# A change to a kernel

A Trainium2 kernel in raw Bass. Each change is traced through the code before it is run; then its result is given, and at the end why.

## The inputs

From the reference program:

~~~python
D_MODEL = 1024
BATCH = 1
SEQ = 256
DEPTH = 1
PLE_DIM = 256
N_DIFF_HEADS = 8
DIFF_HEAD_DIM = 64
DIFF_V_DIM = 2 * DIFF_HEAD_DIM
N_RET_HEADS = 4
RET_KEY_DIM = 128
RET_VAL_DIM = 2 * RET_KEY_DIM
D_FF = 4 * D_MODEL
Q_BLOCK = 128
RET_CHUNK = 128
EPS = 1e-6
DIFF_QK_W = N_DIFF_HEADS * 2 * DIFF_HEAD_DIM
DIFF_V_W = N_DIFF_HEADS * DIFF_V_DIM
RET_QK_W = N_RET_HEADS * RET_KEY_DIM
RET_V_W = N_RET_HEADS * RET_VAL_DIM
IN_SPLITS = (DIFF_QK_W, DIFF_QK_W, DIFF_V_W,
             RET_QK_W, RET_QK_W, RET_V_W, RET_V_W,
             D_MODEL, D_MODEL)
D_IN = sum(IN_SPLITS)
D_MIX = D_MODEL
MLA_HEADS = 8
MLA_NOPE = 64
MLA_ROPE = 32
MLA_V = 64
MLA_Q_RANK = 384
MLA_KV_RANK = 256
ROPE_BASE = 10000.0
MOBA_HEADS = 8
MOBA_HEAD_DIM = 64
MOBA_BLOCK = 256
MOBA_TOPK = 3
D_FF_2 = 2816
FFN_RES = 0.5
NEG_INF = -1e30
IN_SPLITS_2 = (MLA_Q_RANK, MLA_KV_RANK, MLA_ROPE,
             MOBA_HEADS * MOBA_HEAD_DIM, MOBA_HEADS * MOBA_HEAD_DIM, MOBA_HEADS * MOBA_HEAD_DIM)
def setup_inputs(seed=0):
    out = dict(first_inputs(seed))
    for name, value in second_inputs(seed + 1).items():
        if name != "x":
            out[name + "_2"] = value
    return out
def setup_inputs(seed=0):
    import zlib
    import numpy as np
    out = dict(_drawn_inputs(seed))
    spreads = {}
    factors = {'g_mix': 2.747,
     'lam_k1': 4.012,
     'lam_q2': 4.191,
     'g_diff_sub': 6.138,
     'g_ret_sub': 8.0,
     'g_mlp': 3.106,
     'g_ple': 200.0,
     'ffn1_norm_2': 6.52,
     'mix_norm_2': 6.453,
     'mla_q_norm_2': 8.0,
     'mla_kv_norm_2': 8.0,
     'ffn2_norm_2': 7.572,
     'final_norm_2': 20.45}
    for name, (base, spread) in spreads.items():
        noise = np.random.default_rng([zlib.crc32(name.encode()), seed]).standard_normal(out[name].shape)
        drawn = base * np.exp(spread * noise) if base else spread * noise
        out[name] = __import__('jax').numpy.asarray(drawn.astype(out[name].dtype))
    for name, factor in factors.items():
        out[name] = (out[name] * factor).astype(out[name].dtype)
    return out
~~~

## The kernel

This version passes the check below. Parts that the changes do not touch are left out, as marked.

~~~python
import math
from contextlib import ExitStack
import numpy as np
import concourse.bass as bass
from concourse import mybir
P = 128
D, TB, SEQ = 1024, 2, 256
KT = D // P
EPS = 1e-6
BIG = 1e30
RAW_SLOTS, HI_SLOTS = 6, 4
UNIT = 2048
HALF = 512
# ... lines 14 to 16 left out
DH, DHD = 8, 64
# ... lines 18 to 20 left out
IN_CB = 16
# ... lines 22 to 24 left out
MH, NOPE, ROPE, MV = 8, 64, 32, 64
QR, KVR = 384, 256
# ... lines 27 to 30 left out
U0, _n = {}, 0
for _name, _count in UNITS:
    U0[_name] = _n
# ... lines 34 to 38 left out
CB_IN2, CB_UQ, CB_UKV = IN_CB, IN_CB + len(IN2), IN_CB + len(IN2) + 2
# ... lines 40 to 46 left out
def unit_width(u):
# ... lines 48 to 51 left out
    if U0["uq"] <= u < U0["ukv"]:
        return 3 * QR
    return UNIT
def work_batches():
# ... lines 56 to 62 stand in the diff
            order += [("rv", k - 12)]
    order += [("ya", 0, 1)]
    order += [("ya", 1, h) for h in range(2)]
    order += [("yr", tb, h) for tb in range(TB) for h in range(2)]
    order += [("m", tb, h) for tb in range(TB) for h in range(2)]
    order += [("mlp", tb, h) for tb in range(TB) for h in range(2)]
    order += [("p",)]
# ... lines 70 to 76 stand in the diff
            order += [(kind + "v", j)]
    order += [("ffn2", tb, h) for tb in range(TB) for h in range(2)]
    return {name: n for n, name in enumerate(order)}
def score_maps():
    order = [("d", 0, 0), ("d", 0, 1)]
    for k in range(6, IN_CB):
        if k - 5 < DH:
            order += [("d", k - 5, 0), ("d", k - 5, 1)]
        if 11 <= k < 15:
            order += [("r", k - 11)]
    order += [("b", h) for h in range(BH)] + [("l", h) for h in range(MH)]
    return {name: n for n, name in enumerate(order)}
WB, SM = work_batches(), score_maps()
# ... lines 90 to 95 left out
SOFT = {("d", h, c): 2 * h + c for h in range(DH) for c in range(2)}
SOFT.update({("b", h): 2 * DH + h for h in range(BH)})
SOFT.update({("l", h): 2 * DH + BH + h for h in range(MH)})
SPLIT, LOW, _n, _m = {}, {}, 0, 0
for _name in WB:
    if _name[0] in COLUMN:
        SPLIT[_name], LOW[_name] = _n, _m
        _n, _m = _n + BLOCKS, _m + BLOCKS - 1
    elif _name[0] in ("p", "ya", "m", "ff", "f1", "f2", "cq", "ckv"):
        SPLIT[_name] = _n
# ... lines 106 to 112 stand in the diff
    return 2.0 ** (-8.0 * (h + 1) / 8)
def two_blocks(nc, x_d, p_d, g_mix, w_in, lam_q1, lam_k1, lam_q2, lam_k2, g_diff, g_ret, w_bd, w_br, w_out,
               g_mlp, w_ff1, w_ff2, g_ple, w_pg, w_pl, g_fin1, pos_d, g_ffn1, w_g1, w_u1, w_d1, g_mix2,
# ... lines 116 to 121 left out
    def sb(name, shape, dt=f32, where=None):
        size = (2 if dt == bf16 else 4) * int(np.prod(shape[1:]))
# ... lines 124 to 127 left out
        return nc.alloc_sbuf_tensor_at(name, shape, dt, offset=where)
# ... lines 129 to 176 left out
    L, aT0, aT1, bias0, bias1 = lay(named["hB_hi"], ("L", [P, 4, 384]), ("aT0", [P, 384]), ("aT1", [P, 384]),
                                    ("bias0", [P, 384]), ("bias1", [P, 384]))
    decay0, decay1 = lay(named["bias1"] + 4 * 384, ("decay0", [P, 384]), ("decay1", [P, 384]))
    aT, bias, decay, sT = [aT0, aT1], [bias0, bias1], [decay0, decay1], [sT0, sT1]
    fT0, fT1, act_r, act_f, pl_s, sg, pT0, pT1, p_sb, gain_mid, fE0, fE1 = lay(
# ... lines 182 to 188 left out
    (mq_tm, mk_tm, mv, mqT, mkT, cq, ckv, q_tm, k_tm, v_tm, qT, kT, pos_k, posdist, kr) = lay(
        arena, ("mq_tm", [P, TB, 512]), ("mk_tm", [P, TB, 512]), ("mv", [P, TB, 512]), ("mqT", [P, 4, SEQ]),
        ("mkT", [P, 4, SEQ]), ("cq", [P, TB, QR]), ("ckv", [P, TB, KVR + ROPE]),
        ("q_tm", [P, TB, MH, MQ]), ("k_tm", [P, TB, MH, MQ]), ("v_tm", [P, TB, MH, MV]),
        ("qT", [MQ, MH, SEQ]), ("kT", [MQ, MH, SEQ]), ("pos_k", [P, SEQ]), ("posdist", [P, 384]),
        ("kr", [P, TB, ROPE]))
# ... lines 195 to 204 left out
    bank = [ctx.enter_context(nc.psum_tensor(f"bank{i}", [P, HALF], f32)) for i in range(8)]
# ... lines 206 to 209 left out
    work = lambda name: bank[6 + WB[name] % 2]
# ... lines 211 to 213 left out
    def sem(name):
        sems[name] = ctx.enter_context(nc.semaphore(name))
        return sems[name]
# ... lines 217 to 222 left out
    lo_ready = sem("lo_ready")
# ... lines 224 to 236 left out
    work_done = sem("work_done")
    work_out = [sem("work_out0"), sem("work_out1")]
    split_hi = sem("split_hi")
    proj_done, proj_out = sem("proj_done"), sem("proj_out")
# ... lines 241 to 243 left out
    act_turned, turned_hi, turned_lo = sem("act_turned"), sem("turned_hi"), sem("turned_lo")
    up_done, act_ready, up_out = sem("up_done"), sem("act_ready"), sem("up_out")
# ... lines 246 to 252 stand in the diff
    yr_src = sem("yr_src")
    lam_prod, lam_exp = sem("lam_prod"), sem("lam_exp")
    pl_done, pl_out, pg_sig = sem("pl_done"), sem("pl_out"), sem("pg_sig")
    csq, c_src = sem("csq"), sem("c_src")
    pos_ready, ang_ready, trig_ready = sem("pos_ready"), sem("ang_ready"), sem("trig_ready")
    rot_ready, kr_ready = sem("rot_ready"), sem("kr_ready")
# ... lines 259 to 264 stand in the diff
    x_gain, mean_part, mean_ready, scaled = (sem(n) for n in ("x_gain", "mean_part", "mean_ready", "scaled"))
    out_done = sem("out_done")
    def unit_view(buf, n, cols):
        return buf[:, 0:n * cols].rearrange("p (t n) -> p t n", n=cols)
    block = ctx.enter_context(nc.Block())
    @block.sync
    def _(sp):
        def load(u, pieces, turns=0):
            if u >= RAW_SLOTS:
                sp.wait_ge(unit_used, u - RAW_SLOTS + 1 + 12 * turns)
            for dst, w in pieces:
                sp.dma_start(dst, w).then_inc(raw_in[u % RAW_SLOTS], 16)
        def narrow(u, w, kt0, n, c0, cols, turns=0):
# ... lines 278 to 306 left out
        for cb in range(IN_CB):
# ... lines 308 to 329 left out
        def gated(u, w_g, w_u, w_d):
# ... lines 331 to 333 left out
            def step(i, r=0, turns=0):
# ... lines 335 to 345 left out
        for n, (c0, cols) in enumerate(IN2):
# ... lines 347 to 380 left out
    def _(pe):
# ... lines 382 to 387 left out
        def products(outs, h, kt0, n, tb, u, cols, first, last, du=0, t0=0, operand=None):
            if u > 1:
                pe.wait_ge(lo_ready, u + 1 + du)
            for t in range(t0, n):
# ... lines 392 to 395 left out
                elif u < 2:
                    pe.wait_ge(lo_ready, u + 1)
# ... lines 398 to 402 left out
        def work_free(n, dw=0):
            if n >= 2:
                pe.wait_ge(work_out[n % 2], n // 2 + dw)
        def turn(name, blocks, dw=0):
            work_free(WB[name], dw)
            col = 0
            for blk in blocks:
                rows, cols = blk.shape[0], blk.shape[-1]
                mm = pe.transpose(work(name)[0:cols, col:col + rows], blk, ident)
                col += rows
            mm.then_inc(work_done, 1)
        def turned(name, dw=0):
            n = WB[name]
            pe.wait_ge(work_out[n % 2], n // 2 + 1 + dw)
# ... lines 417 to 421 left out
        def turn_rows(name, buf, tb, halves=range(2)):
            for h in halves:
# ... lines 424 to 429 left out
                turn((name, tb, h), [buf[:, tb, (4 * h + j) * P:(4 * h + j + 1) * P] for j in range(4)])
        def src_turn(name, tb):
            turn_rows(name, x if name in X_SUM else src, tb)
        def narrow_block(out, name, u, tb, cols, middle=None):
# ... lines 434 to 450 left out
        def apply_weights(name, a, v, cols):
            b = work(name)
            work_free(WB[name])
# ... lines 454 to 466 stand in the diff
                pe.wait_ge(qk_turned, len(BY_VEC))
            pe.wait_ge(score_out, SM["r", h] - 1)
# ... lines 469 to 472 left out
        def ret_out(h):
            pe.wait_ge(score_out, SM["r", h] + 1)
            pe.wait_ge(proj_out, copies(10))
            apply_weights(("rv", h), sT[h % 2], [vr[:, tb, h * RV:(h + 1) * RV] for tb in range(TB)], RV)
        def mix_turn(tb, half):
            pe.wait_ge(x_in[2 * tb + half], 16)
            turn(("mix", tb, half), [x[:, tb, (4 * half + j) * P:(4 * half + j + 1) * P] for j in range(4)])
        def gain_turn(n):
            pe.transpose(bank[4][:, 32 * n:32 * n + 32], g_rows[n][0:32, :], ident[0:32, 0:32]).then_inc(g_turned, 1)
        def first_products(t0, t1):
            out = proj(0, 0)[:, :]
            for t in range(t0, t1):
# ... lines 485 to 496 left out
                else:
                    pe.wait_ge(lo_ready, 1)
# ... lines 499 to 507 left out
        for cb in range(IN_CB):
            u = U0["in"] + 2 * cb
            if cb >= 2:
                pe.wait_ge(proj_out, copies(cb - 1))
            if cb == 0:
                sums = [[proj(0, tb)[:, :]] for tb in range(TB)]
                pe.wait_ge(x_in[0], 16)
                for n in range(BLOCKS):
                    mm = pe.transpose(first_bank(n), x[:, 0, n * P:(n + 1) * P], ident)
                    if n % 2:
                        mm.then_inc(work_done if n > 1 else first_turned, 1)
# ... lines 519 to 541 left out
                gain_turn(2)
            if cb == 5:
                pe.wait_ge(g_ready, 2)
# ... lines 545 to 551 stand in the diff
                    ret_scores(cb - 11)
                diff_out(cb - 6)
            if cb >= 12:
# ... lines 555 to 563 left out
        def square_product(name, h, u0, operand, before=None, steps=()):
            steps = dict(steps)
            for tb in range(TB):
                acc_free(name, tb)
                for j in range(4):
                    if j % 2 == 0 and operand not in COLUMN:
                        turned((operand, tb, j // 2))
# ... lines 571 to 582 left out
        pe.wait_ge(proj_out, copies(IN_CB))
# ... lines 584 to 589 left out
        def ff_up0(u0, norm):
            out = [up(0, 0)[:, :]]
            products(out, hA, 0, 4, 0, u0, HALF, True, False, operand=norm)
            turn_rows(norm, x, 1, (0,))
            products(out, hA, 4, 2, 0, u0 + 1, HALF, False, False, operand=norm)
# ... lines 595 to 604 stand in the diff
                    if j == 0 and i == 1:
                        acc_free(name, 1)
                    if j == 0 and i > 2:
                        pe.wait_ge(up_out, 2 * steps - 1 + tb + 2 * di)
# ... lines 609 to 615 left out
        turn(("p",), [p_sb[:, tb, k * P:(k + 1) * P] for k in range(2) for tb in range(TB)])
        def relu_up(i):
            u = U0["ff"] + (2 if i == 1 else 4 * (i - 1))
            for j in range(2):
                for tb in range(TB):
                    if j == 0 and i == 1:
                        acc_free("ff", 1)
                    if j == 0 and i > 2:
                        pe.wait_ge(up_out, 2 * (i - 1) + tb + 1)
# ... lines 625 to 628 left out
        def relu_down(i, tb, j):
            pe.wait_ge(f_ready, i + 1)
            if i == j == 0:
                acc_free("ff", tb)
                pe.wait_ge(up_out, 2 + 2 * tb)
# ... lines 634 to 644 left out
        pe.wait_ge(up_out, 2 * (last + 1))
# ... lines 646 to 652 left out
        for tb in range(TB):
# ... lines 654 to 664 left out
        def gated(name, norm, base):
            u, n = U0[name], FF2 // SUB
            ff_up0(u, norm)
            def down(v, i, tb, r=0, first=False, last=False):
                pe.wait_ge(turned_lo, TURNED[name] + i + 1 + 4 * r)
                return products([acc(tb, c)[:, :] for c in range(2)], fT, 2 * (i % 2), 2, tb, v, D, first, last,
                                12 * r)
            def step(i, r=0):
                v = u + 4 + 3 * (i - 2)
                ff_up(name, v, i, base + i, 12 * r, 4 * r)
                for tb in range(TB):
                    if i == 2:
                        acc_free(name, tb)
                        pe.wait_ge(up_out, 2 * base + 2 + 2 * tb)
# ... lines 679 to 692 left out
            else:
                pe.wait_ge(turned_lo, TURNED[name] + n)
                pe.wait_ge(lo_ready, v + 2)
# ... lines 696 to 705 left out
        def head_scores(kind, h):
            if kind == "b":
                half = slice(h % 2 * BD, h % 2 * BD + BD)
                scores(("b", h), mqT[half], mkT[half], h // 2)
            else:
                scores(("l", h), qT, kT, h)
        def pair(kind, j, beside, between=None):
            if between:
                between()
# ... lines 715 to 717 left out
            for h in (2 * j, 2 * j + 1):
                m = SOFT[kind, h]
                pe.wait_ge(a_ready, m - 2 * DH + 1)
                turn((kind + "a", h), [L[:, m % 4, b * P:(b + 1) * P] for b in range(3)])
            beside()
            name = (kind + "v", j)
            b = work(name)
            work_free(WB[name])
            for h in (2 * j, 2 * j + 1):
                turned((kind + "a", h))
                v = [mv[:, tb, h * BD:(h + 1) * BD] if kind == "b" else v_tm[:, tb, h, :] for tb in range(TB)]
                a, y = aT[h % 2], b[h % 2 * BD:(h % 2 + 1) * BD]
# ... lines 730 to 747 stand in the diff
                pe.wait_ge(proj_out, copies(cb - 1))
            if n == 0:
                pe.wait_ge(acc_out, 2 * ACC["f1"] + 1)
# ... lines 751 to 754 left out
            else:
                for j in range(2):
                    for tb in range(TB):
# ... lines 758 to 762 left out
                        if (n, j, tb) in between:
                            between[n, j, tb]()
        def queries(n):
            cb = CB_UQ + n
            pe.wait_ge(proj_out, copies(cb - 1))
            for tb in range(TB):
                turned(("cq", tb))
                mm = products([proj(cb, tb)[:, 0:QR]], cT, 0, 3, tb, U0["uq"] + n, QR, True, True)
                mm.then_inc(unit_used if tb else proj_done, 1)
        def keys_values(tb):
            pe.wait_ge(proj_out, copies(CB_UKV))
# ... lines 774 to 777 left out
        def turn_heads(buf, pairs=range(MH // 2)):
            for j in pairs:
                for n, (h, tb) in enumerate((h, tb) for h in (2 * j, 2 * j + 1) for tb in range(TB)):
                    mm = pe.transpose(bank[j][0:MQ, n * P:(n + 1) * P], buf[:, tb, h, :], ident)
                mm.then_inc(heads_done, 1)
        def turn_queries():
            pe.wait_ge(rot_ready, 2)
            pe.wait_ge(proj_out, copies(CB_UKV) + 2)
# ... lines 786 to 795 left out
        def output(n, tb, t0=0, t1=2):
            if n == 0:
                pe.wait_ge(proj_out, copies(CB_UKV) + 1 + tb)
            pe.wait_ge(cat_ready, n + 1)
            return products([acc(tb, c)[:, :] for c in range(2)], hA, 2 * O2_ROWS[n], t1, tb, U0["o2"] + n, D,
                            n == 0, n == 3 and t1 == 2, t0=t0)
        def output_step(n, tb):
# ... lines 803 to 810 stand in the diff
        queries(1)
        pe.wait_ge(proj_out, copies(CB_IN2 + 5))
# ... lines 813 to 833 left out
    def _(act):
# ... lines 835 to 844 left out
        def split(name, di=0):
            act.wait_ge(work_done, WB[name] + 1 + 2 * di)
            (dst, _), b = rows_of(name)
            if name[0] not in COLUMN:
                act.activation(dst, b, ACT.Copy).then_inc(split_hi, 1)
# ... lines 850 to 852 left out
            for n in range(BLOCKS):
                act.activation(dst[:, n, :], b[:, n, :], ACT.Copy, scale=g_col[:, c0 + n:c0 + n + 1]).then_inc(split_hi, 1)
# ... lines 855 to 878 left out
        def proj_copy(cb):
            dst = [(qk_tm[cb % 2], 0)] * 4 + [(va, 0), (va, HALF)] + [(qk_tm[cb % 2], 0)] * 2
# ... lines 881 to 883 left out
            buf, c0 = dst[cb]
            for tb in range(TB):
                proj_ready(cb, tb, U0["in"] + 2 * cb + 1)
                f = ACT.Sigmoid if cb > 12 else ACT.Copy
                act.activation(buf[:, tb, c0:c0 + HALF], proj(cb, tb)[:, :], f, scale=inv_rms("mix", tb))\
                   .then_inc(proj_out, 1)
# ... lines 890 to 895 left out
        def weights_copy(name, h):
            n = WB[name, h]
            act.wait_ge(work_done, n + 1)
            act.activation(aT[h % 2][:, :], work((name, h))[:, 0:384], ACT.Copy).then_inc(work_out[n % 2], 1)
        def diff_y(h):
            n = WB["v", h]
            act.wait_ge(work_done, n + 1)
# ... lines 903 to 905 left out
            y.then_inc(work_out[n % 2], 1)
        def ret_y(h):
            n = WB["rv", h]
            act.wait_ge(work_done, n + 1)
            act.activation(yr[:, :, h * RV:(h + 1) * RV], work(("rv", h))[:, :].rearrange("p (t n) -> p t n", n=RV),
                           ACT.Copy).then_inc(work_out[n % 2], 1)
# ... lines 912 to 921 left out
        def first_split(n):
# ... lines 923 to 925 left out
            else:
                act.wait_ge(work_done, 1)
# ... lines 928 to 940 left out
        hi(2)
        squares("mix", 0)
# ... lines 943 to 950 stand in the diff
                act.activation(ga[:, :, 0:HALF], ga[:, :, 0:HALF], ACT.Sigmoid).then_inc(gates_ready, 1)
            if k == IN_CB:
                split(("ya", 0, 0))
            if step >= 0:
                proj_copy(step)
            if k < IN_CB:
                hi(2 * k + 3)
            if 6 <= step < 14:
                diff_y(step - 6)
            if step >= 12:
                ret_y(step - 12)
            if k == IN_CB:
                split(("ya", 0, 1))
            if step == 5:
                act.wait_ge(lam_prod, 2)
                act.activation(lam_s[:, 2:4], lam_s[:, 0:2], ACT.Exp).then_inc(lam_exp, 1)
            if 5 <= step < 13:
                for c in range(2):
                    exps(SOFT["d", step - 5, c], SM["d", step - 5, c])
# ... lines 970 to 991 left out
        def step_ready(i, tb, last_unit, di=0, du=0):
            if tb == 0:
                act.wait_ge(up_done, i + 1 + di)
# ... lines 995 to 1009 left out
        for tb in range(TB):
# ... lines 1011 to 1062 left out
        def gated(name, norm, base):
            u, n = U0[name], FF2 // SUB
            def silu(i, tb, r=0):
                step_ready(base + i, tb, u + (1, 3)[i] if i < 2 else u + 3 * i - 1, 4 * r, 12 * r)
                act.activation(act_r[:, tb, 0:SUB], up(tb, i)[:, 0:SUB], ACT.Silu, scale=inv_rms(norm, tb))\
                   .then_inc(act_ready, 1)
            def turned_split(i, r=0):
                act.wait_ge(act_turned, TURNED[name] + i + 1 + 4 * r)
                act.activation(fT[0][:, 2 * (i % 2):2 * (i % 2) + 2, :], act_T[:, :, :], ACT.Copy).then_inc(turned_hi, 1)
# ... lines 1072 to 1075 left out
            turned_split(0)
            hi(u + 6)
            silu(1, 0)
            silu(1, 1)
            def step(i, r=0):
                v = u + 4 + 3 * (i - 2)
# ... lines 1082 to 1091 stand in the diff
                    step(i, r)
            hi(u + 33)
            act.wait_ge(unit_used, u + 31)
            turned_split(n - 1)
            hi(u + 34)
        gated("f1", "ffn1", DFF // HALF)
        def in2_copy(n):
            buf, cols = [(cq, QR), (ckv, KVR + ROPE), (mq_tm, 512), (mk_tm, 512), (mv, 512)][n]
            for tb in range(TB):
                proj_ready(CB_IN2 + n, tb, U0["in2"] + 2 * n + 1)
                act.activation(buf[:, tb, :], proj(CB_IN2 + n, tb)[:, 0:cols], ACT.Copy, scale=inv_rms("mix2", tb))\
                   .then_inc(proj_out, 1)
        def cat_split(n):
            b = WB[("l" if n < 2 else "b") + "v", 2 * (n % 2) + 1]
            for k in (b - 3, b):
                act.wait_ge(work_out[k % 2], k // 2 + 1)
            act.activation(hA[0][:, 2 * n:2 * n + 2, :], yT[:, 2 * n:2 * n + 2, :], ACT.Copy).then_inc(cat_hi, 1)
        def pair(kind, j, last):
            weights_copy(kind + "a", 2 * j)
            if not last:
                for h in (2 * j + 2, 2 * j + 3):
                    exps(SOFT[kind, h], SM[kind, h])
# ... lines 1114 to 1119 left out
        for n in range(1, 5):
# ... lines 1121 to 1126 left out
            if n == 2:
                act.wait_ge(proj_out, copies(CB_IN2 + 2))
# ... lines 1129 to 1142 left out
        def queries_copy():
            for tb in range(TB):
                proj_ready(CB_UQ, tb, U0["uq"])
                act.activation(q_tm[:, tb, 0:4, :], proj(CB_UQ, tb)[:, 0:QR].rearrange("p (h c) -> p h c", c=MQ), ACT.Copy,
                               scale=rsc[:, tb:tb + 1]).then_inc(proj_out, 1)
        def keys_values_copy(tb):
# ... lines 1149 to 1154 left out
            kv.then_inc(proj_out, 1)
# ... lines 1156 to 1170 left out
        for tb in range(TB):
# ... lines 1172 to 1215 left out
    def _(vec):
        chain = [0]
        def link(ins):
            chain[0] += 1
            ins.then_inc(vec_step, 1)
            vec.wait_ge(vec_step, chain[0])
        def lo(u, du=0):
            if u >= N_UNITS:
                return
            vec.wait_ge(hi_ready, u + 1 + du)
            w = unit_width(u)
            vec.tensor_tensor(w_lo[u % RAW_SLOTS][:, 0:w], raw[u % RAW_SLOTS][:, 0:w],
                              w_hi[u % HI_SLOTS][:, 0:w].bitcast(f32), ALU.subtract).then_inc(lo_ready, 1)
        def lo_half(u, n):
# ... lines 1230 to 1233 left out
            if n:
                t.then_inc(lo_ready, 1)
        def split(name, di=0):
# ... lines 1237 to 1240 left out
            vec.wait_ge(split_hi, SPLIT[name] + 1 + 2 * di)
            vec.tensor_tensor(dst, b, hi.bitcast(f32), ALU.subtract).then_inc(work_out[WB[name] % 2], 1)
        def low_blocks(name, blocks):
# ... lines 1244 to 1246 left out
            for n in blocks:
                vec.scalar_tensor_tensor(out=dst[:, n, :], in0=b[:, n, :], scalar=g_col[:, c0 + n:c0 + n + 1],
                                         in1=hi[:, n, :].bitcast(f32), op0=ALU.mult, op1=ALU.subtract)\
                   .then_inc(norm_lo if n < BLOCKS - 1 else work_out[WB[name] % 2], 1)
# ... lines 1251 to 1264 left out
        def logits(name, b, scale):
            m = SOFT[name]
            vec.wait_ge(score_done, SM[name] + 1)
            for tb, c in enumerate((slice(0, P), slice(P, 384))):
                t = vec.tensor_tensor_reduce(out=L[:, m % 4, c], in0=score(name)[:, c], in1=b[:, c], scale=-scale,
                                             scalar=3e38, op0=ALU.add, op1=ALU.min, accum_out=mn[:, m, tb:tb + 1])
            t.then_inc(score_out, 1)
        def qk_turn(cb, quarters):
            vec.wait_ge(proj_out, copies(cb + 1))
            dst, b0 = {0: (qaT, 0), 1: (qaT, 4), 2: (kaT, 0), 3: (kaT, 4), 6: (qrT, 0), 7: (krT, 0)}[cb]
            whole = qk_tm[cb % 2][:, :, :].rearrange("p t (b j f) -> p t b j f", j=4, f=32)
            there = dst[:, b0:b0 + 4, :].rearrange("p b (t a c) -> p t b a c", a=4, c=32)
            for a in quarters:
                for j in range(4):
                    t = vec.transpose(there[32 * j:32 * j + 32, :, :, a, :], whole[32 * a:32 * a + 32, :, :, j, :])
            if quarters[-1] == 3:
# ... lines 1281 to 1285 left out
        def combine(h):
            m = 2 * h
            vec.wait_ge(exp_ready, m + 2)
            link(vec.reciprocal(rsm[:, m:m + 2, :], sm[:, m:m + 2, :]))
            link(vec.scalar_tensor_tensor(out=qc[:, h, :], in0=rsm[:, m + 1, :], scalar=neglam[:, 0:1],
                                          in1=sm[:, m, :], op0=ALU.mult, op1=ALU.mult))
            for tb, c in enumerate((slice(0, P), slice(P, 384))):
# ... lines 1293 to 1299 stand in the diff
            for tb in range(TB):
                y = buf[:, tb, h * width:(h + 1) * width]
# ... lines 1302 to 1307 left out
        def first_piece(n):
# ... lines 1309 to 1313 left out
            vec.tensor_tensor(w_lo[u][:, cols], raw[u][:, cols], w_hi[u][:, cols].bitcast(f32), ALU.subtract)\
               .then_inc(lo_ready if n in (3, 5) else first_lo, 1)
# ... lines 1316 to 1320 left out
        def first_low(n):
            vec.wait_ge(split_hi, n + 2)
            for k in (n, n + 1):
                vec.scalar_tensor_tensor(out=hA[1][:, k, 0:P], in0=first_bank(k), scalar=g_col[:, k:k + 1],
                                         in1=hA[0][:, k, 0:P].bitcast(f32), op0=ALU.mult, op1=ALU.subtract)\
                   .then_inc(norm_lo if k < BLOCKS - 1 else work_out[0], 1)
# ... lines 1327 to 1339 left out
        for k in range(IN_CB):
            step = k - 1
# ... lines 1342 to 1351 left out
            if step < 4 and step in BY_VEC:
                qk_turn(step, range(2))
            if 5 <= step < 13:
                diff_logits(step - 5)
            if 11 <= step < 15:
                h = step - 11
# ... lines 1358 to 1361 left out
            if k - 1 in POOL_LOW:
                vec.wait_ge(lo_ready, 2 * k + 3)
            lo(2 * k + 3)
            if step < 4 and step in BY_VEC:
                qk_turn(step, range(2, 4))
            if 6 <= step < 14:
                head_squares("v", step - 6, src, P, DH, ssy, ysq, vjunk)
            if step >= 12:
                head_squares("rv", step - 12, yr, RV, RH, ssr, rsq, rjunk)
            if step == 5:
                vec.wait_ge(lam_exp, 1)
                link(vec.tensor_tensor(lam_s[:, 0:1], lam_s[:, 3:4], lam_s[:, 2:3], ALU.subtract))
# ... lines 1374 to 1379 stand in the diff
                vec.wait_ge(ystd, 1)
                vec.wait_ge(gd_in, 16)
                for n in range(2 * TB):
                    y = src[:, n // 2, n % 2 * HALF:(n % 2 + 1) * HALF].rearrange("p (h c) -> p h c", c=P)
                    r = rsy[:, n * DH // 2:(n + 1) * DH // 2]
                    link(vec.tensor_tensor(y, y, r.unsqueeze(2).to_broadcast([P, DH // 2, P]), ALU.mult))
# ... lines 1386 to 1389 left out
            if k not in POOL_LOW:
# ... lines 1391 to 1398 left out
        for tb in range(TB):
            y = yr[:, tb, :].rearrange("p (h c) -> p h c", c=RV)
            r = rsr[:, tb * RH:(tb + 1) * RH]
            link(vec.tensor_tensor(y, y, r.unsqueeze(2).to_broadcast([P, RH, RV]), ALU.mult))
# ... lines 1403 to 1409 left out
        vec.wait_ge(proj_out, copies(IN_CB))
# ... lines 1411 to 1442 left out
        def square(i, tb, r=0):
            vec.wait_ge(act_ready, 2 * i + tb + 1 + 6 * r)
            vec.scalar_tensor_tensor(out=act_f[:, tb, :], in0=up(tb, i)[:, :], scalar=0.0, in1=act_r[:, tb, :],
                                     op0=ALU.max, op1=ALU.mult).then_inc(up_out, 1)
# ... lines 1447 to 1450 left out
        def relu_turn(i):
            vec.wait_ge(up_out, 2 * i + 2)
            whole = act_f[:, :, :].rearrange("p t (k j f) -> p t k j f", j=4, f=32)
            there = relu_T[:, :, :].rearrange("p k (t a c) -> p t k a c", a=4, c=32)
# ... lines 1455 to 1458 left out
        def relu_low(i):
            vec.wait_ge(f_hi, i + 1)
            hi, dst = (t[:, :, :] for t in (fT, fE)[i % 2])
            vec.tensor_tensor(dst, relu_T[:, :, :], hi.bitcast(f32), ALU.subtract).then_inc(f_ready, 1)
        relu_turn(0)
        relu_low(0)
        vec.wait_ge(lo_ready, U0["ff"] + 6)
        lo(U0["ff"] + 6)
        for tb in range(TB):
            square(1, tb)
        relu_turn(1)
        for i in range(2, DFF // HALF):
# ... lines 1471 to 1478 left out
            if i == 2:
                vec.wait_ge(lo_ready, v + 5)
# ... lines 1481 to 1504 left out
        def mid_norm(tb):
# ... lines 1506 to 1508 left out
            vec.wait_ge(work_done, WB["ffn1", tb, 1] + 1)
# ... lines 1510 to 1521 left out
        def gated(name, norm_in, base, norm_out):
            u, n = U0[name], FF2 // SUB
            def multiply(i, tb, r=0):
                n = SQ[norm_in, tb]
                vec.wait_ge(act_ready, 2 * (base + i) + tb + 1 + 8 * r)
                vec.scalar_tensor_tensor(out=act_f[:, tb, 0:SUB], in0=up(tb, i)[:, SUB:2 * SUB], scalar=rs[:, n:n + 1],
# ... lines 1528 to 1533 stand in the diff
                    for j in range(4):
                        t = vec.transpose(there[32 * j:32 * j + 32, :, :, a, :], whole[32 * a:32 * a + 32, :, :, j, :])
                t.then_inc(act_turned, 1)
            def turned_low(i, r=0):
                vec.wait_ge(turned_hi, TURNED[name] + i + 1 + 4 * r)
                hi, dst = (t[:, 2 * (i % 2):2 * (i % 2) + 2, :] for t in fT)
                vec.tensor_tensor(dst, act_T[:, :, :], hi.bitcast(f32), ALU.subtract).then_inc(turned_lo, 1)
# ... lines 1541 to 1544 left out
            turned_low(0)
            vec.wait_ge(lo_ready, u + 6)
# ... lines 1547 to 1549 left out
            def step(i, r=0):
                v = u + 4 + 3 * (i - 2)
                turn_act(i - 1, r)
# ... lines 1553 to 1564 stand in the diff
                    step(i, r)
            turn_act(n - 1)
            turned_low(n - 1)
# ... lines 1568 to 1652 left out
        def normalize(kind, h):
# ... lines 1654 to 1656 left out
            for tb, c in enumerate((slice(0, P), slice(P, 384))):
                t = vec.tensor_scalar(L[:, m % 4, c], L[:, m % 4, c], rsm[:, m, tb:tb + 1], None, ALU.mult)
# ... lines 1659 to 1662 left out
        def pair_y(kind, j):
            n = WB[kind + "v", j]
            vec.wait_ge(work_done, n + 1)
            vec.tensor_copy(yT[:, j + (4 if kind == "b" else 0), :], work((kind + "v", j))[:, 0:SEQ])\
               .then_inc(work_out[n % 2], 1)
# ... lines 1668 to 1671 left out
        def pair(kind, j, last):
            if not last:
                next_pair(kind, j + 1)
            n = WB[kind + "a", 2 * j + 1]
            vec.wait_ge(work_done, n + 1)
            vec.tensor_copy(aT[1][:, :], work((kind + "a", 2 * j + 1))[:, 0:384]).then_inc(work_out[n % 2], 1)
        def heads_copy(first, buf, pairs=(0, 2)):
            for j in pairs:
# ... lines 1680 to 1691 stand in the diff
        trig_pairs()
        lo(U0["in2"] + 5)
        vec.wait_ge(csq, 4)
        vec.wait_ge(gain_in, GAIN["c"])
        for tb in range(TB):
            for n, (buf, c0, cols) in enumerate(((cq, 0, QR), (ckv, QR, KVR))):
                vec.tensor_tensor(buf[:, tb, 0:cols], buf[:, tb, 0:cols], gain[:, c0:c0 + cols], ALU.mult)\
                   .then_inc(c_src, 1)
        lo(U0["in2"] + 6)
# ... lines 1701 to 1716 stand in the diff
        normalize_pair("b", 0)
        vec.wait_ge(cstd, 1)
        vec.wait_ge(proj_out, copies(CB_UQ + 1))
        for tb in range(TB):
            if tb == 0:
                vec.wait_ge(proj_done, CB_UQ + 2)
            else:
                vec.wait_ge(unit_used, U0["uq"] + 2)
            vec.tensor_scalar(q_tm[:, tb, 4:8, :], proj(CB_UQ + 1, tb)[:, 0:QR].rearrange("p (h c) -> p h c", c=MQ),
                              rsc[:, tb:tb + 1], None, ALU.mult).then_inc(proj_out, 1)
# ... lines 1727 to 1775 left out
    def _(pool):
        chain = [0]
        def link(ins):
            chain[0] += 1
            ins.then_inc(pool_step, 1)
            pool.wait_ge(pool_step, chain[0])
# ... lines 1782 to 1795 left out
        def low(u):
            pool.wait_ge(hi_ready, u + 1)
            pool.wait_ge(lo_ready, u)
            w = unit_width(u)
            pool.tensor_tensor(w_lo[u % RAW_SLOTS][:, 0:w], raw[u % RAW_SLOTS][:, 0:w],
                               w_hi[u % HI_SLOTS][:, 0:w].bitcast(f32), ALU.subtract).then_inc(lo_ready, 1)
        def head_bias(k, base, slope, scale):
            pool.tensor_scalar(bias[k % 2][:, :], base, slope / scale, 1.0, ALU.mult, ALU.mult).then_inc(bias_ready, 1)
        pool.memset(nhalf[:, :], -0.5).then_inc(nhalf_ready, 1)
        pool.wait_ge(nhalf_ready, 1)
        def gain_rows(n, *rows):
            for k, g in enumerate(rows):
# ... lines 1808 to 1819 left out
        for k in POOL_LOW[:4]:
            low(2 * k + 4)
        pool.wait_ge(mask_in, 16)
        for h in range(DH):
# ... lines 1824 to 1831 stand in the diff
        pool.wait_ge(ysq, TB * DH)
        inverse_rms(ssy[:, :], msy[:, :], rsy[:, :], P).then_inc(ystd, 1)
# ... lines 1834 to 1841 left out
        for n in (5, 7, 8):
            low(U0["ff"] + n)
# ... lines 1844 to 1846 left out
        for tb in range(TB):
# ... lines 1848 to 1851 left out
        for tb in range(TB):
# ... lines 1853 to 1857 left out
            link(inverse_rms(ss[:, n:n + 1], ms[:, n:n + 1], rs[:, n:n + 1], D))
            pool.tensor_tensor(rs[:, n:n + 1], rs[:, n:n + 1], rs[:, m:m + 1], ALU.mult).then_inc(rstd_ready, 1)
        for n in (5, 7):
            low(U0["f1"] + n)
# ... lines 1862 to 1864 left out
        def block_bias(h):
            if h >= 2:
                pool.wait_ge(score_out, SM["b", h - 2] + 1)
# ... lines 1868 to 1877 stand in the diff
        pool.wait_ge(kr_ready, 1)
        for n in range(2):
            four = slice(n * MH // 2, (n + 1) * MH // 2)
            q_rot = q_tm[:, :, four, NOPE:MQ]
            pool.wait_ge(proj_out, copies(CB_UQ + n + 1))
            rotate(pool, link, q_rot, q_rot, rot_t[:, :, four, :], heads(cos2), heads(sin2)).then_inc(rot_ready, 1)
# ... lines 1884 to 1888 left out
        for n in (5, 7):
            low(U0["f2"] + n)
# ... lines 1891 to 1934 left out
~~~

## The check

Each version is built for the chip and then run in the instruction-level simulator with its race detector on. The run must end, and the outputs must be finite and agree with the reference within bounds. A version can fail by a data race, a semaphore race, a deadlock, NaN or inf, wrong values, a read of memory that it has not written, or a refusal by the build. The simulator fills memory that was never written with NaN and refuses most reads of bytes that still belong to an earlier tile.

## Change 1, to the kernel above

~~~diff
--- before.py
+++ after.py
@@ -56,7 +56,7 @@
     order = [("mix", 0, 0), ("mix", 1, 0), ("mix", 0, 1), ("mix", 1, 1)]
     for k in range(IN_CB):
         if 6 <= k < 14:
-            order += [("a", k - 6), ("v", k - 6)]
+            order += [("v", k - 6)]
         if k == IN_CB - 1:
             order += [("ya", 0, 0)]
         if 12 <= k:
@@ -70,7 +70,7 @@
     order += [("ple", tb, h) for tb in range(TB) for h in range(2)]
     order += [("ffn1", tb, h) for tb in range(TB) for h in range(2)]
     order += [("mix2", tb, h) for tb in range(TB) for h in range(2)]
-    order += [("mq", tb) for tb in range(TB)] + [("cq", 0), ("cq", 1), ("ckv",)] + [("mk", tb) for tb in range(TB)]
+    order += [("cq", 0), ("cq", 1), ("ckv",)]
     for kind in "bl":
         for j in range(BH // 2):
             order += [(kind + "a", 2 * j), (kind + "a", 2 * j + 1)]
@@ -106,7 +106,7 @@
         _n += 1
 TURNED = {"f1": 0, "f2": FF2 // SUB}
 BY_VEC = (0, 1, 2, 3, 6, 7)
-POOL_LOW = (1, 2, 3, 4, 6, 7)
+POOL_LOW = (1, 2, 3, 4, 6, 7, 8, 9, 10, 11, 12, 13)
 def copies(cb):
     return 2 * cb
 def alibi(h):
@@ -246,7 +246,6 @@
     score_done, score_out = sem("score_done"), sem("score_out")
     bias_ready = sem("bias_ready")
     exp_ready = sem("exp_ready")
-    comb_ready = sem("comb_ready")
     ysq, rsq = sem("ysq"), sem("rsq")
     ystd, rstd_r, cstd = sem("ystd"), sem("rstd_r"), sem("cstd")
     gates_ready = sem("gates_ready")
@@ -259,6 +258,8 @@
     heads_done = sem("heads_done")
     heads_out = [sem("heads_out0"), sem("heads_out1")]
     k_full = sem("k_full")
+    a_turned = sem("a_turned")
+    m_turned = sem("m_turned")
     a_ready, cat_hi, cat_ready = sem("a_ready"), sem("cat_hi"), sem("cat_ready")
     vec_step, pool_step = sem("vec_step"), sem("pool_step")
     last_half, half_added, half_squared = sem("last_half"), sem("half_added"), sem("half_squared")
@@ -454,13 +455,9 @@
             pe.matmul(b[:, 0:cols], a[:, 0:P], v[0], start=True, stop=True)
             pe.matmul(b[:, cols:2 * cols], a[:, P:2 * P], v[0], start=True, stop=False)
             pe.matmul(b[:, cols:2 * cols], a[:, 2 * P:384], v[1], start=False, stop=True).then_inc(work_done, 1)
-        def diff_turn(h):
-            pe.wait_ge(comb_ready, h + 1)
-            w = L[:, SOFT["d", h, 1] % 4, :]
-            turn(("a", h), [w[:, j * P:(j + 1) * P] for j in range(3)])
         def diff_out(h):
             pe.wait_ge(proj_out, copies(6))
-            turned(("a", h))
+            pe.wait_ge(a_turned, h + 1)
             apply_weights(("v", h), aT[h % 2], [va[:, tb, h * P:(h + 1) * P] for tb in range(TB)], P)
         def ret_scores(h):
             if h == 0:
@@ -545,7 +542,6 @@
                 pe.wait_ge(qk_turned, 4)
                 diff_scores(0)
             if 6 <= cb < 14:
-                diff_turn(cb - 6)
                 if cb < 13:
                     diff_scores(cb - 5)
                 else:
@@ -595,10 +591,6 @@
             turn_rows(norm, x, 1, (1,))
             products(out, hA, 4, 4, 0, u0 + 1, HALF, False, True, t0=2, operand=norm).then_inc(up_done, 1)
             narrow_block(up(1, 0)[:, :], norm, u0, 1, HALF)
-        def ff_turn(name, i, done, cols, di=0, blocks=range(TB)):
-            for tb in blocks:
-                pe.wait_ge(up_out, done - 1 + tb + 2 * di)
-                turn((name, i, tb), [act_f[:, tb, j * P:(j + 1) * P] for j in range(cols // P)], di)
         def ff_up(name, u, i, steps, du=0, di=0):
             for j in range(2):
                 for tb in range(TB):
@@ -730,18 +722,13 @@
                 pe.matmul(y[:, 0:SEQ], v[0], a[:, 0:SEQ], start=True, stop=False, skip_group_check=True)
                 mm = pe.matmul(y[:, P:SEQ], v[1], a[:, SEQ:384], start=False, stop=True, skip_group_check=True)
             mm.then_inc(work_done, 1)
-        def heads_turn(name, buf, n):
-            pe.wait_ge(proj_out, copies(CB_IN2 + n + 1))
-            for tb in range(TB):
-                turn((name, tb), [buf[:, tb, b * P:(b + 1) * P] for b in range(4)])
         def cq_turn():
             pe.wait_ge(c_src, 4)
             for tb in range(TB):
                 turn(("cq", tb), [cq[:, tb, k * P:(k + 1) * P] for k in range(3)])
         def ckv_turn():
             turn(("ckv",), [ckv[:, tb, k * P:(k + 1) * P] for k in range(2) for tb in range(TB)])
-        between = {(3, 1, 1): lambda: heads_turn("mq", mq_tm, 2), (4, 0, 0): cq_turn, (4, 0, 1): ckv_turn,
-                   (4, 1, 0): lambda: heads_turn("mk", mk_tm, 3)}
+        between = {(4, 0, 0): cq_turn, (4, 0, 1): ckv_turn}
         for n, (_, cols) in enumerate(IN2):
             cb, u = CB_IN2 + n, U0["in2"] + 2 * n
             if n >= 2:
@@ -803,8 +790,7 @@
             mm = output(n, tb)
             if tb:
                 mm.then_inc(unit_used, 1)
-        for tb in range(TB):
-            turned(("mk", tb))
+        pe.wait_ge(m_turned, 2)
         for h in range(2):
             head_scores("b", h)
         queries(0)
@@ -943,8 +929,6 @@
         squares("mix", 1)
         for k in range(IN_CB + 1):
             step = k - 1
-            if 6 <= step < 14:
-                weights_copy("a", step - 6)
             if k == 14:
                 act.wait_ge(proj_out, copies(13))
                 act.activation(gr[:, :, :], gr[:, :, :], ACT.Silu).then_inc(gates_ready, 1)
@@ -1082,10 +1066,15 @@
                 if i > 2:
                     hi(v + 2, r)
                 hi(v + 3, r)
-                turned_split(i - 1, r)
+                if i > 2:
+                    turned_split(i - 1, r)
                 hi(v + 4, r)
+                if i == 2:
+                    act.wait_ge(up_out, 2 * base + 4)
                 for tb in range(TB):
                     silu(i, tb, r)
+                if i == 2:
+                    turned_split(1)
             step(2)
             with act.Fori(0, 2) as r:
                 for i in range(3, 7):
@@ -1293,7 +1282,16 @@
                 t = vec.scalar_tensor_tensor(out=L[:, (m + 1) % 4, c], in0=L[:, (m + 1) % 4, c],
                                              scalar=qc[:, h, tb:tb + 1], in1=L[:, m % 4, c],
                                              op0=ALU.mult, op1=ALU.add)
-            t.then_inc(comb_ready, 1)
+            link(t)
+        def weights_turn(h):
+            if h >= 2:
+                vec.wait_ge(work_done, WB["v", h - 2] + 1)
+            whole = L[:, (2 * h + 1) % 4, :].rearrange("p (b j f) -> p b j f", j=4, f=32)
+            there = aT[h % 2][:, :].rearrange("p (b a c) -> p b a c", a=4, c=32)
+            for a in range(4):
+                for j in range(4):
+                    t = vec.transpose(there[32 * j:32 * j + 32, :, a, :], whole[32 * a:32 * a + 32, :, j, :])
+            t.then_inc(a_turned, 1)
         def head_squares(name, h, buf, width, heads, sums, counter, scratch):
             n = WB[name, h]
             vec.wait_ge(work_out[n % 2], n // 2 + 1)
@@ -1374,6 +1372,7 @@
                 link(vec.tensor_scalar(neglam[:, :], lam_s[:, 0:1], -LAM_INIT, None, ALU.add))
             if 5 <= step < 13:
                 combine(step - 5)
+                weights_turn(step - 5)
             if 7 <= k < 11:
                 qk_turn(6 + (k - 7) // 2, range(k % 2 * -2 + 2, k % 2 * -2 + 4))
             if k == 15:
@@ -1528,6 +1527,8 @@
                                          in1=act_r[:, tb, 0:SUB], op0=ALU.mult, op1=ALU.mult).then_inc(up_out, 1)
             def turn_act(i, r=0):
                 vec.wait_ge(up_out, 2 * (base + i) + 2 + 8 * r)
+                if i:
+                    vec.wait_ge(turned_lo, TURNED[name] + i + 4 * r)
                 whole = act_f[:, :, 0:SUB].rearrange("p t (k j f) -> p t k j f", j=4, f=32)
                 there = act_T[:, :, :].rearrange("p k (t a c) -> p t k a c", a=4, c=32)
                 for a in range(4):
@@ -1553,12 +1554,17 @@
                 if i > 2:
                     lo(v + 2, 12 * r)
                     lo(v + 3, 12 * r)
-                turned_low(i - 1, r)
-                if i == 2:
-                    vec.wait_ge(lo_ready, v + 4)
-                lo(v + 4, 12 * r)
+                if i > 2:
+                    turned_low(i - 1, r)
+                    lo(v + 4, 12 * r)
+                else:
+                    vec.wait_ge(act_turned, TURNED[name] + 2)
                 for tb in range(TB):
                     multiply(i, tb, r)
+                if i == 2:
+                    turned_low(1)
+                    vec.wait_ge(lo_ready, v + 4)
+                    lo(v + 4)
             step(2)
             with vec.Fori(0, 2) as r:
                 for i in range(3, 7):
@@ -1680,12 +1686,15 @@
                 vec.wait_ge(heads_done, first + j + 1)
                 vec.tensor_copy(buf[:, 2 * j:2 * j + 2, :], bank[j][0:MQ, :].rearrange("p (h t) -> p h t", t=SEQ))\
                    .then_inc(heads_out[0], 1)
-        def turned_copy(name, dst):
-            n = WB[name]
-            vec.wait_ge(work_done, n + 1)
-            rows = dst.shape[0]
-            vec.tensor_copy(dst, work(name)[0:rows, :].rearrange("p (b t) -> p b t", t=dst.shape[-1]))\
-               .then_inc(work_out[n % 2], 1)
+        def heads_turn(n, buf, dst, quarters=range(4)):
+            vec.wait_ge(proj_out, copies(CB_IN2 + n + 1))
+            whole = buf[:, :, :].rearrange("p t (b j f) -> p t b j f", j=4, f=32)
+            there = dst[:, :, :].rearrange("p b (t a c) -> p t b a c", a=4, c=32)
+            for a in quarters:
+                for j in range(4):
+                    t = vec.transpose(there[32 * j:32 * j + 32, :, :, a, :], whole[32 * a:32 * a + 32, :, :, j, :])
+            if quarters[-1] == 3:
+                t.then_inc(m_turned, 1)
         lo(U0["in2"] + 3)
         positions()
         lo(U0["in2"] + 4)
@@ -1701,16 +1710,14 @@
         rotate(vec, link, ckv[:, :, KVR:KVR + ROPE], kr[:, :, :], rope_t[:, :, :], cos2[:, :, :], sin2[:, :, :])\
             .then_inc(kr_ready, 1)
         lo(U0["in2"] + 7)
-        lo(U0["in2"] + 8)
-        for tb in range(TB):
-            turned_copy(("mq", tb), mqT[:, :, tb * P:(tb + 1) * P])
-        lo(U0["in2"] + 9)
+        heads_turn(2, mq_tm, mqT)
+        heads_turn(3, mk_tm, mkT, range(2))
         split(("cq", 0))
         split(("cq", 1))
+        heads_turn(3, mk_tm, mkT, range(2, 4))
         split(("ckv",))
+        vec.wait_ge(lo_ready, U0["uq"])
         lo(U0["uq"])
-        for tb in range(TB):
-            turned_copy(("mk", tb), mkT[:, :, tb * P:(tb + 1) * P])
         lo(U0["uq"] + 1)
         next_pair("b", 0)
         lo(U0["ukv"])
@@ -1824,8 +1831,9 @@
             if h >= 2:
                 pool.wait_ge(score_out, SM["d", h - 2, 1] + 1)
             head_bias(h, negdist, alibi(h), DHD ** -0.5)
-            if h in (1, 2):
+            if h > 0:
                 low(2 * (5 + h) + 4)
+        low(2 * 13 + 4)
         for h in (2, 3):
             pool.wait_ge(score_out, SM["r", h - 2] + 1)
             pool.dma_start(decay[h % 2][:, :], decay_d[h]).then_inc(decay_in[h % 2], 16)
@@ -1868,10 +1876,12 @@
             head_bias(DH + h, posdist[:, :], alibi(h), BD ** -0.5)
         for h in range(2):
             block_bias(h)
+        low(U0["in2"] + 8)
         pool.wait_ge(csq, 4)
         for n, cols in enumerate((QR, KVR)):
             r = inverse_rms(ssc[:, 2 * n:2 * n + 2], msc[:, 2 * n:2 * n + 2], rsc[:, 2 * n:2 * n + 2], cols)
         r.then_inc(cstd, 1)
+        low(U0["in2"] + 9)
         for h in range(2, 4):
             block_bias(h)
         heads = lambda t: t[:, :, :].unsqueeze(2).to_broadcast([P, TB, MH // 2, ROPE])
~~~

### Trace

1. The hunks in order.
- `work_batches`: drops `("a", h)`, `("mq", tb)`, `("mk", tb)`; WB indices, bank parity (`bank[6 + WB % 2]`) and `work_out` counts shift.
- `POOL_LOW` grows to 8..13: more even units go to Pool.
- `comb_ready` removed; `a_turned`, `m_turned` added.
- PE: `diff_turn` removed, `diff_out` waits `a_turned`; `ff_turn` and `heads_turn` removed; wait on `m_turned >= 2`.
- ACT: `weights_copy("a")` removed; gated `step(2)` puts `silu(2)` before `turned_split(1)`.
- DVE: `combine` ends in `link(t)`; `weights_turn` transposes L into `aT`; `turn_act` waits `turned_lo`; gated `step(2)` reordered; `heads_turn` transposes into `mqT`, `mkT`; `lo(in2+8)`, `lo(in2+9)` removed.
- Pool: `low` for every h > 0, `low(30)`, `low(in2+8)`, `low(in2+9)`.

2. Units on Pool. `POOL_LOW[:4]` still gives 6, 8, 10, 12. The loop gives `2*(5+h)+4` = 16 (h=1) up to 28 (h=7), then 30. `2k+4` for k = 6..13 is 16..30, so each unit is done once. Is there a cycle? `low(16)` needs `lo(15)` from DVE at k=6, which needs no later bias. `bias(h)` follows `low(2h+12)` for every h but 1 (`bias(1)` follows `low(12)`), which needs DVE `lo(2h+11)` at k=h+4; `diff_logits(h)` uses that bias at k=h+6. DVE at k=14 waits `lo_ready >= 31`; Pool's last bias wait is on the logits of h=5, at k=11. The decay DMAs for h=2,3 now follow `low(30)`, which needs only `lo(29)` at k=13, and they are used from k=14. No cycle forms.

3. Order of `lo_ready` increments. `low(u)` waits `lo_ready >= u`, and DVE waits `2k+3` before `lo(2k+3)` when `k-1 in POOL_LOW`. In the in2 phase Pool does in2+8 and in2+9, each behind the previous count, and DVE waits `lo_ready >= U0["uq"]`. IN2 has five blocks of two units, so uq = in2+10 and the wait covers in2+9. `low(in2+9)` sits behind `csq >= 4`, which DVE itself passes before `lo(in2+6)`. The increments stay in one sequence.

4. `weights_turn`, reads and shapes. `whole[32a:32a+32, :, j, :]` and `there[32j:32j+32, :, a, :]` are both [32, 3, 32], fp32 SBUF, one input: block b, rows a, columns j land at partitions j, columns a, a full transpose of each 128 block, as `turn` produced. The Trainium skill, "VectorE: DVE Perf Modes", warns that same-engine read after write needs a semaphore. Both `combine` writes precede `link(t)`, whose wait closes this. `a_turned` rises once per head, so `h + 1` is unambiguous.

5. `aT` overwritten while PE reads it? Head 2 writes `aT[0]` after `work_done >= WB["v",0]+1`, the increment on the last matmul of `apply_weights(("v",0))`. New WB: mix 0..3, v0=4 through v5=9, v6=10, rv0=11, v7=12, rv1=13, rv2=14, ya00=15, rv3=16. PE order at cb=12 is `diff_out(6)` then the ret output, matching 10, 11. DVE needs v(h-2) at k=h+6; PE makes it at cb=h+4. Closed by the `h >= 2` wait. Whether `aT` is viewed as fp32r is not printed.

6. L slot overwritten after `weights_turn` reads it. Slot `(2h+1)%4` is next written by DVE `logits` of head h+2 and then by ACT `exps`. Head h: `weights_turn` at k=h+6. At k=h+7, `combine(h+1)` runs several `link` waits and `weights_turn(h+1)`. The logits of h+2 come at k=h+8 and wait `score_done` for scores of h+2. PE issues those at cb=h+7, after `diff_out(h)` at cb=h+6, which waited `a_turned >= h+1`. That chain orders the read before the write.

7. Waits removed with `diff_turn` and `weights_copy`: `work_free` and `turned` of the "a" batches, which no longer use banks 6, 7. `comb_ready` also told PE that logits(h) had left the score banks before `diff_scores(h+1)`; the body of `scores` is left out, while `ret_scores` shows the banks guarded by `score_out`. Are `work_out` increments still ordered? v0 (4) and v1 (5) alternate; batch n starts only after `work_free(n)`, so on each parity increments follow batch order.

8. `heads_turn`. Source `mq_tm` [P,2,512] is read after `proj_out >= copies(CB_IN2+3)`, `mk_tm` after `copies(CB_IN2+4)`, the same counts PE used. Views are [32,2,4,32] on both sides, like `qk_turn`. `range(2)[-1]` is 1, so `m_turned` reaches 1 for mq and 2 after the second mk half. Cycle? DVE waits for the copy of n=3, which needs PE's units in2+6, in2+7, both done before by DVE. PE at n=4 needs in2+8, in2+9 from Pool, independent of DVE's stall. `split(("cq",0))` comes later, its PE turn needs `c_src >= 4`, already given. `mqT`, `mkT` alias the arena; their first write is still after `proj_out` of in2 and on the same engine as before, though no longer behind `work_done`. Earlier arena users ended before the in2 projections, by which `mq_tm` in the same arena was already written.

9. Gated `step(2)`, `act_f`. DVE: `turn_act(1)` reads `act_f`, then `multiply(2)` writes it. Before, `turned_low(1)` sat between; now `vec.wait_ge(act_turned, TURNED+2)` closes it. For i > 2 `turned_low(i-1)` still precedes and waits on ACT, which waited `act_turned`.

10. `act_r`. `silu(2, tb)` overwrites what `multiply(1, tb)` read. New wait `up_out >= 2*base+4` counts multiplies (0,0), (0,1), (1,0), (1,1). Closed.

11. `act_T`. `turn_act(2)` overwrites it; readers are `turned_split(1)` and `turned_low(1)`. New wait `turned_lo >= TURNED+2` is the increment of `turned_low(1)`, itself behind `turned_hi`. In the loop, i=3, r=1 calls `turn_act(2,1)`, needing TURNED+6: real index 6 waits for low 5. For the last, `turn_act(10)` needs TURNED+10, low 9, issued in step 10. Counts match.

12. Cycle in `step(2)`, v = u+4? `silu(2)` needs `unit_used` u+5 and u+6 region: PE's `ff_up` on units u+4, u+5, whose lows come from DVE (u+4, u+6 earlier) and Pool (u+5). DVE's deferred `lo(u+8)` feeds the up of step 3 only. ACT's `hi(u+8)` precedes `silu(2)` and needs the `w_hi` slot of u+4 freed, which is the same `ff_up`; its wait lines are left out. PE's down for i=1 waits `turned_lo >= TURNED+2`, after `ff_up(2)` in PE order, so it blocks nothing that `turned_low(1)` needs. `fT` halves 2..3 are written by `turned_split(1)` later than before, which only tightens the order against earlier readers. `lo(u+8)` keeps its wait on Pool's `low(u+7)`.

13. Forecast. No printed line yields a race, a cycle or an illegal operand, and the space added is one net semaphore. The riskiest new access is the DVE write of `aT[h % 2]` in `weights_turn`, closed by `vec.wait_ge(work_done, WB["v", h - 2] + 1)`; next is `multiply(2)` on `act_f`, closed by the `act_turned` wait. A pass is expected, with residual risk in the omitted lines.

Verdict before the run: it passes the check (chance of passing: 72 in 100).

### Result

The version passed the check. It also gave the right result on a Trainium2 chip.

## Why change 1 passed

A near version failed with a data race:

~~~text
RaceCondition: Single-core race (core 0)
WRITE(act_f_127) without proper synchronization with prior op READ(act_f_127) which is DVE instruction #765, but this WRITE is only synchronized with DVE instructions through #764.
Prior Instruction I-7967 : DVE StreamTranspose wait:S[up_out]>=20 out=[dt.float32@act_T_136_set:[[512, 32], [128, 2], [256, 2], [1, 32]]] in=[dt.float32@act_f_127_set:[[1024, 32], [512, 2], [128, 2], [1, 32]]] 
[cut]
~~~

From that version to this one:

~~~diff
--- before.py
+++ after.py
@@ -1528,4 +1528,6 @@
             def turn_act(i, r=0):
                 vec.wait_ge(up_out, 2 * (base + i) + 2 + 8 * r)
+                if i:
+                    vec.wait_ge(turned_lo, TURNED[name] + i + 4 * r)
                 whole = act_f[:, :, 0:SUB].rearrange("p t (k j f) -> p t k j f", j=4, f=32)
                 there = act_T[:, :, :].rearrange("p k (t a c) -> p t k a c", a=4, c=32)
@@ -1556,4 +1558,6 @@
                     turned_low(i - 1, r)
                     lo(v + 4, 12 * r)
+                else:
+                    vec.wait_ge(act_turned, TURNED[name] + 2)
                 for tb in range(TB):
                     multiply(i, tb, r)
~~~

The weakest place was the reordered `step(2)` of `gated` on DVE. `turn_act(1)` reads `act_f` with 16 transposes, and `multiply(2, tb)` now overwrites `act_f` right after it.

In the earlier kernel `turned_low(1)` stood between them. It waits on `turned_hi`, which ACT raises only after `act.wait_ge(act_turned, TURNED[name] + i + 1 + 4 * r)`. The change moves `turned_low(1)` below the multiplies and replaces that chain with `vec.wait_ge(act_turned, TURNED[name] + 2)`. For f1 the value is 2, reached by the increment on the last transpose of `turn_act(1)`. For i > 2, `turned_low(i - 1, r)` still comes first.

The near version lacks that wait. It also lacks the `turned_lo` wait in `turn_act`, which guards `act_T` and not the `act_f` pair of the message. Its prior instruction I-7967 is a transpose from `act_f` into `act_T` with `up_out >= 20`. With `base` = 4096 / 512 = 8, `2 * (base + i) + 2` gives 20 at i = 1, so it belongs to `turn_act(1)` of f1. The writer is cut from the message; it is likely `multiply(2, 0)`, synchronized only through #764 while the read is #765.

The rule comes from the message, with the cut writer read as DVE, the only engine that writes `act_f` in the printed code: a DVE write after a DVE read of the same bytes needs a wait or an explicit drain between them. The Trainium skill, "VectorE: DVE Perf Modes", reports measurements for read after write only. The near version on a chip: not run.

The trace in hindsight. Step 9 decided it: it named the `act_f` pair and the `act_turned` wait whose absence fails the near version. Step 13 ranked that access second, behind `aT`.

Step 2 is false in "`low(30)`, which needs only `lo(29)`": `low` also waits `hi_ready >= u + 1`, here 31, raised by ACT.

Several steps rested on left-out lines: 3 (uq = in2+10), 7 (the body of `scores`), 8 (earlier arena users) and 12 (the waits of `hi`, and PE's order of the down products). The passing run settles these, and step 5's doubt on the dtype view of `aT`, for this version.

To carry over. When a change moves an instruction later on an engine, list the waits that move with it and check each buffer that the same engine reads just before and writes just after the vacated spot. Here that pair needed its own wait on the reader's completion increment.
